# A change to a kernel

A Trainium2 kernel in Tile. Each change is traced through the code before it is run; then its result is given, and at the end why.

## The inputs

From the reference program:

~~~python
D_MODEL = 1024
BATCH = 1
SEQ = 512
DEPTH = 2
GRID_W = 64
CTX_LEN = 256
N_AB_LAYERS = (DEPTH + 1) // 2
N_C_LAYERS = DEPTH // 2
RW_HEADS = 8
RW_HEAD_DIM = 64
RW_DIM = RW_HEADS * RW_HEAD_DIM
DECAY_LORA = 64
ICLR_LORA = 64
GATE_LORA = 128
RW_COLS = 3 * RW_DIM + 2 * DECAY_LORA + 2 * ICLR_LORA + GATE_LORA
RW_SPLITS = (RW_DIM, 2 * RW_DIM, 3 * RW_DIM, 3 * RW_DIM + DECAY_LORA, 3 * RW_DIM + 2 * DECAY_LORA,
             3 * RW_DIM + 2 * DECAY_LORA + ICLR_LORA, 3 * RW_DIM + 2 * DECAY_LORA + 2 * ICLR_LORA)
LN_X_EPS = 64e-5
MLA_HEADS = 8
MLA_NOPE = 64
MLA_ROPE = 32
MLA_V = 64
MLA_QK = MLA_NOPE + MLA_ROPE
MLA_Q_RANK = 384
MLA_KV_RANK = 256
MLA_COLS = MLA_Q_RANK + MLA_KV_RANK + MLA_ROPE
AB_IN = RW_COLS + MLA_COLS
AB_OUT = RW_DIM + MLA_HEADS * MLA_V
GQA_HEADS = 16
GQA_KV_HEADS = 4
GQA_HEAD_DIM = 64
GQA_IN = (GQA_HEADS + 2 * GQA_KV_HEADS) * GQA_HEAD_DIM
N_EXPERTS = 16
N_GROUPS = 4
EXPERTS_PER_GROUP = N_EXPERTS // N_GROUPS
TOP_K = 2
~~~

The reference program's inputs, by name, type and shape:

~~~text
x: float32 [1, 512, 1024]
c: float32 [1, 1024]
ctx: float32 [1, 256, 1024]
c_ctx: float32 [1024]
ada_w: float32 [2, 1024, 6144]
ada_b: float32 [2, 6144]
norm1_g: float32 [2, 1024]
norm2_g: float32 [2, 1024]
ab_w_in: float32 [1, 1024, 2592]
ab_w_out: float32 [1, 1024, 1024]
rw_mu: float32 [1, 1920]
rw_w0: float32 [1, 2, 512]
rw_w2: float32 [1, 2, 64, 512]
rw_a0: float32 [1, 2, 512]
rw_a2: float32 [1, 2, 64, 512]
rw_k_k: float32 [1, 512]
rw_k_a: float32 [1, 512]
rw_r_k: float32 [1, 8, 64]
rw_g2: float32 [1, 128, 512]
rw_ln_w: float32 [1, 512]
rw_ln_b: float32 [1, 512]
mla_g_qa: float32 [1, 384]
mla_w_q_up: float32 [1, 384, 768]
mla_g_kva: float32 [1, 256]
mla_w_kv_up: float32 [1, 256, 1024]
mla_g_q: float32 [1, 96]
mla_g_k: float32 [1, 96]
gqa_w_in: float32 [1, 1024, 1536]
gqa_w_out: float32 [1, 1024, 1024]
gqa_g_q: float32 [1, 64]
gqa_g_k: float32 [1, 64]
router_w: float32 [1024, 16]
router_b: float32 [16]
moe_w_gate: float32 [2, 16, 1024, 256]
moe_w_up: float32 [2, 16, 1024, 256]
moe_w_down: float32 [2, 16, 256, 1024]
shared_w_gate: float32 [2, 1024, 256]
shared_w_up: float32 [2, 1024, 256]
shared_w_down: float32 [2, 256, 1024]
~~~

## The kernel

This version passes the check below. Parts that the changes do not touch are left out, as marked.

~~~python
import numpy as np
from contextlib import ExitStack, nullcontext
import concourse.bass as bass
import concourse.tile as tile
from concourse import mybir
# ... lines 6 to 12 stand in the diff
class Plan:
    ENG={'tensor':'PE','vector':'DVE','scalar':'ACT','gpsimd':'POOL','sync':'SP'}
    class Eng:
        def __init__(self,plan,name): self.plan,self.name,self.real=plan,name,getattr(plan.nc,name)
        def __getattr__(self,m):
            f=getattr(self.real,m)
            if not callable(f): return f
            def call(*a,**k):
                if not self.plan.on: return f(*a,**k)
# ... lines 22 to 32 stand in the diff
        self.tc,self.nc,self.on=tc,nc,False
        for n in self.ENG: setattr(self,n,Plan.Eng(self,n))
# ... lines 35 to 41 stand in the diff
        ps,pn=x.ap[0]; ps=max(ps,1); p0=x.offset//ps; f0=x.offset%ps
        m=np.zeros(1,np.int64)
        for s,n in x.ap[1:]: m=(m[:,None]+s*np.arange(n)[None,:]).ravel() if s else m
        m=np.unique(m)+f0; lo=int(m.min()); b=np.zeros(int(m.max())-lo+1,np.uint8); b[m-lo]=1
        return x.tensor.name,p0,p0+pn,int.from_bytes(np.packbits(b,bitorder='little').tobytes(),'little')<<lo
    def keep(self,eng,m,f,a,k):
        isap=lambda x: hasattr(x,'tensor') and hasattr(x,'ap')
        outs=[]; ins=[]
        items=[(str(i),x) for i,x in enumerate(a)]+list(k.items())
        for n,x in items:
            if not isap(x): continue
            (outs if n in ('0','out','accum_out') else ins).append(x)
        i=len(self.ops); deps=set(); mmul=m in ('matmul','transpose') and eng=='tensor'; dma=m=='dma_start'
        for x,w in [(x,False) for x in ins]+[(x,True) for x in outs]:
            if dma and x.tensor.name.startswith('in_'): continue
            if x.ap[0][0]==0 or (dma and not self.onchip(x)): nm,p0,p1,mk=x.tensor.name,0,1,1
            else: nm,p0,p1,mk=self.area(x)
            if not self.onchip(x): self.dram.add(nm)
            R=self.acc.setdefault(nm,[])
            for (j,q0,q1,mj,wj,pej) in R:
                if (w or wj) and not (w and wj and dma and nm in self.dram) and p0<q1 and q0<p1 and ((mk&mj) or (mmul and w and wj and pej)): deps.add(j)
            R.append((i,p0,p1,mk,w,mmul))
            if nm in self.prev:
                deps.update(self.users.get(self.prev[nm],()))
            self.users.setdefault(nm,set()).add(i)
        deps.discard(i)
        lh=k.get('lhsT'); sh=None
        if mmul:
            l=lh if lh is not None else a[1]; sh=(l.ap[0][1],)
        o=outs[0]; n=1
        for s,c in o.ap[1:]: n*=c
        nin=1
        if ins:
            for s,c in ins[0].ap[1:]: nin*=c
        op=dict(i=i,eng=eng,m=m,f=f,a=a,k=k,deps=deps,seg=SEG[0],n=n,nin=nin,p=o.ap[0][1],sh=sh,out=o.tensor.name,psum=any(self.inpsum(x) for x in ins+outs))
        op['t']=self.cost(op); self.ops.append(op)
        return Plan.Later(op)
    class Later:
        def __init__(self,op): self.op=op
        @property
        def ins(self): return self
    def onchip(self,x): return x.space!=DRAM
# ... lines 84 to 90 stand in the diff
            if o['p']==32: return c*0.4
            return c*(0.34 if k==64 and n>64 else 1.0)
        if e=='vector':
            if 'scan' in m: return 0.1+n*0.0022
# ... lines 95 to 101 stand in the diff
        for s,c in o['a'][1].ap: b*=c
        row=4*min(self.row(x) for x in o['a'][:2])
        return b/(3.4e5 if row>=2048 else 2.4e5 if row>=1024 else 1e5)
# ... lines 105 to 110 left out
    def stop(self):
        self.on=False; ops=self.ops; N=len(ops)
        G=[]; gi=[0]*N; last=None
        for o in ops:
            key=(o['seg'],o['m'],o['sh'],o['n']) if o['eng']=='tensor' else None
            if key and last and last[0]==key and len(G[last[1]])<32 and not any(d>G[last[1]][0] and gi[d]!=last[1] for d in o['deps']): G[last[1]].append(o['i']); gi[o['i']]=last[1]; continue
            gi[o['i']]=len(G); G.append([o['i']])
# ... lines 118 to 125 stand in the diff
        order=[]; st=[k for k in range(len(G)) if nd[k]==0]; c=nd[:]
        while st:
            k=st.pop(); order.append(k)
# ... lines 129 to 131 left out
        assert len(order)==len(G),'groups wait for each other'
        bl=[0.0]*len(G)
        for k in reversed(order): bl[k]=lat[k]+max((bl[s] for s in succ[k]),default=0.0)
        import heapq
        ready={e:[] for e in self.ENG}; fut=[]; free={e:0.0 for e in self.ENG}; dfree=0.0; c=nd[:]; at=[0.0]*len(G); out=[]
        for k in range(len(G)):
            if c[k]==0: heapq.heappush(ready[eng[k]],(-bl[k],k))
        now=0.0; done=0; wake=[]
        while done<len(G):
            for e in self.ENG:
                while free[e]<=now and ready[e]:
# ... lines 143 to 149 stand in the diff
            if fut: nx.append(fut[0][0])
            while wake and wake[0]<=now: heapq.heappop(wake)
            if wake: nx.append(wake[0])
            if not nx: break
            now=max(now,min(nx))
            while fut and fut[0][0]<=now:
                _,k=heapq.heappop(fut)
                for s in succ[k]:
                    c[s]-=1
                    if c[s]==0: heapq.heappush(ready[eng[s]],(-bl[s],s))
        assert done==len(G)
        self.made=now; self.busy={e:sum(t[k] for k in range(len(G)) if eng[k]==e) for e in self.ENG}
        with self.tc.manual_schedule():
            for k in out:
                for i in G[k]: o=ops[i]; o['f'](*o['a'],**o['k'])
        self.ops=[]
MAGIC=0x5f3759df
def rsqrt(nc,sp,x,n,scale,eps,name,bufs=2,e=None):
    e=e or nc.vector
    v=sp.tile([128,n],F32,name=name+"v",bufs=bufs); y=sp.tile([128,n],F32,name=name+"y",bufs=bufs); t=sp.tile([128,n],F32,name=name+"t",bufs=bufs)
    nc.vector.tensor_scalar(v,x,scale,eps,op0=ALU.mult,op1=ALU.add)
    nc.vector.tensor_scalar(y.bitcast(I32),v.bitcast(I32),1,None,op0=ALU.logical_shift_right)
    nc.vector.tensor_scalar(y.bitcast(I32),y.bitcast(I32),-1,MAGIC,op0=ALU.mult,op1=ALU.add)
    for _ in range(3):
        e.tensor_tensor(t,y,y,ALU.mult)
        if e is nc.gpsimd:
            e.tensor_tensor(t,t,v,ALU.mult); e.tensor_scalar(t,t,-0.5,1.5,op0=ALU.mult,op1=ALU.add); e.tensor_tensor(y,t,y,ALU.mult)
        else:
            e.scalar_tensor_tensor(t,t,-0.5,v,op0=ALU.mult,op1=ALU.mult); e.scalar_tensor_tensor(y,t,1.5,y,op0=ALU.add,op1=ALU.mult)
# ... lines 179 to 187 stand in the diff
    def chm(nm): return both(nm,"chm",2)
    LM=[]; TP=[]; TQ=[]; TR=[]; Lb=[]; Tb=[]; RG={}
    def ring(nm,sh,n):
        R=RG.setdefault(nm,[[],0]); i=R[1]%n; R[1]+=1
        if i==len(R[0]): R[0].append((sa if sp is None else sp).tile(sh,F32,name=f"{nm}{i}"))
        return R[0][i]
    Dend=[None,None]; U_={}; seen=set()
    HS=[slice(0,64),slice(64,128)]
    win=lambda w,d: (w,[1,0,5,4,3,2][w])[d]
    chunk=lambda w,d,ci: (ci if d==0 else 1-ci)
    def addy(ps,ch):
        yv=y[:,:,ch*64:ch*64+64]; pv=ps
        if ch in seen: nc.vector.tensor_tensor(yv,pv,yv,ALU.add)
        else: nc.scalar.copy(yv,pv); seen.add(ch)
    def slots(bk,h,c,hp):
        return bk[HS[h],c,hp,h:h+2].rearrange("p a b -> p (a b)")
    def prep(w,d):
        sp=sa; pre=U_.setdefault(w,[])
        wn=win(w,d); t0=wn*128; V=nc.vector
        rkk=sp.tile([128,3,2,4,64],F32,name="rkk",bufs=1)
        nc.sync.dma_start(rkk,K['rkk'][:,:,wn*2:wn*2+2].rearrange("a p c h t -> p a c h t"))
        r,k,kk=rkk[:,0],rkk[:,1],rkk[:,2]
        T4=lambda nm,tag=None: sp.tile([128,2,4,64],F32,tag=tag or nm,name=nm,bufs=1)
        sgw=sp.tile([128,2,4,65],F32,tag="sg",name="sg",bufs=1); sg=vw(sgw,[[261,2],[65,4],[1,64]]); nc.vector.memset(vw(sgw,[[196,2],[65,4]],64),0.0)
        a=T4("a"); lora=((K['w2'],K['tw1'],K['w0h'],sg,d,big("psw")),(K['a2'],K['a1'],K['a0h'],a,1-d,big("psa")))
        for hp in range(4):
# ... lines 214 to 220 stand in the diff
        edge=lambda t,i: vw(t,[[65,4]],(0,324)[i])
        Dw=sp.tile([128,4],F32,name="Dw",bufs=4); De=sp.tile([128,4],F32,name="De",bufs=4)
        wide=lambda t,o,c=None,p=None: vw(t if p is None else t[p],[[260,2],[65,4],[1,64]] if c is None else [[65,4],[1,64]],o+260*(c or 0))
        nc.scalar.activation(E,Z,AF.Exp,scale=CDEC)
        En=T4("En"); nc.scalar.activation(En,wide(Z,1-d),AF.Exp,scale=-CDEC)
        nc.scalar.activation(Dw,edge(Z,d),AF.Exp,scale=-CDEC); nc.scalar.activation(De,edge(Z,1-d),AF.Exp,scale=CDEC)
        if Dend[d] is not None: V.tensor_tensor(Dw,Dw,Dend[d],ALU.mult)
        Dend[d]=De
        f1=lambda t: t.rearrange("p c h t -> p (c h t)")
        bb=T4("bb"); V.scalar_tensor_tensor(f1(bb),f1(a),1.0,f1(kk),op0=ALU.add,op1=ALU.mult)
        kd=T4("kd","sg")
        for hp in range(4): nc.scalar.activation(kd[:,:,hp,:],a[:,:,hp,:],AF.Identity,scale=K['ka2'][:,hp:hp+1],bias=K['ka1'][:,hp:hp+1])
        V.tensor_tensor(kd,kd,k,ALU.mult)
        ar=ring("AR",[128,2,3,4,64],6); bk=ring("BK",[128,2,4,3,64],2)
        for h,hs in enumerate(HS): V.scalar_tensor_tensor(ar[hs,:,h],kk[hs],-2.0,wide(E,d,None,hs),op0=ALU.mult,op1=ALU.mult)
        V.tensor_tensor(ar[:,:,2],r,wide(E,1-d),ALU.mult)
        V.tensor_tensor(bk[:,:,:,0],bb,En,ALU.mult)
        nc.scalar.copy(bk[:,:,:,2],bk[:,:,:,0])
        V.tensor_tensor(bk[:,:,:,1],kd,En,ALU.mult)
        q=T4("q","bb")
        V.tensor_tensor(q,r,kd,ALU.mult)
        psb=big("psb")
        for hp in range(4):
            nc.tensor.matmul(psb[32*hp:32*hp+32,0,:],lhsT=K['hselrk'][:,hp,:],rhs=q[:,:,hp,:],start=True,stop=True,skip_group_check=True,tile_position=(0,32*hp))
        V.tensor_tensor(bon[:,t0:t0+128],psb[:,0,:],bon[:,t0:t0+128],ALU.add)
        pre.append((wn,ar,bk,Dw))
        yield
# ... lines 248 to 280 left out
    def tload(w,ci,adr):
# ... lines 282 to 285 left out
        nc.vector.tensor_tensor(f(Ts),f(Ts),LM[0][HS[ci]],ALU.mult)
        nc.vector.memset(vw(Ts,[[17,16]]),1.0)
    def tinv(w):
        Ts=U_.pop((w,'T')); tmp=ring("tmp",[128,512],1); M=ring("tm",[128,64],1); V=nc.vector
        for q in (1,2):
            nr=3-q
            tv=vw(tmp,[[4,4],[q,nr],[1,q]])
            V.tensor_tensor(tv,vw(Ts,[[68,4],[16,nr],[0,q]],(q+1)*16+q),vw(Ts,[[68,4],[0,nr],[1,q]],q*16),ALU.mult)
            o=vw(Ts,[[68,4],[16,nr],[1,q]],(q+1)*16); V.tensor_tensor(o,o,tv,ALU.add)
        yield
        for n in (4,8):
            for i in range(8//n):
                o=i*136; t3=vw(tmp,[[n*n,n],[n,n],[1,n]]); m=vw(M,[[n,n],[1,n]])
                V.tensor_tensor(t3,vw(Ts,[[16,n],[0,n],[1,n]],o+16*n),vw(Ts,[[0,n],[1,n],[16,n]],o),ALU.mult)
                V.tensor_reduce(m,t3,mybir.AxisListType.X,ALU.add)
                V.tensor_tensor(t3,vw(Ts,[[16,n],[0,n],[1,n]],o+17*n),vw(M,[[0,n],[1,n],[n,n]]),ALU.mult)
                V.tensor_reduce(vw(Ts,[[16,n],[1,n]],o+16*n),t3,mybir.AxisListType.X,ALU.add)
            yield
        for ci in range(2):
            nc.sync.dma_start(blocks(TR[ci]),Ts[HS[ci]])
            for h,hs in enumerate(HS):
                nc.sync.dma_start(TQ[ci][hs,0:4],half(TR[ci],h,0,4)); nc.sync.dma_start(TP[ci][hs,4:8],half(TR[ci],h,4,4))
        yield
    def tmat(w,ci):
        Ad=U_[w,ci][0]; P,Q=TP[ci],TQ[ci]; f=lambda t: t.rearrange("p a b -> p (a b)")
        Aoff=sp.tile([128,2,4,2,64],F32,name="Aoff",bufs=1); ZZ=Aoff.rearrange("p d a b t -> p (d a b t)").rearrange("p (i d a t) -> p i d a t",i=2,d=2,a=4)
        for d in range(2): nc.vector.tensor_tensor(Aoff[:,d],vw(Ad[:,d],[[64,4],[0,2],[1,64]]),vw(K['moff'][d],[[0,4],[64,2],[1,64]]),ALU.mult)
        nc.vector.transpose(f(P[:,0:4]),f(Q[:,0:4])); nc.vector.transpose(f(Q[:,4:8]),f(P[:,4:8]))
        psG=bigm("psG")
        for d in range(2): mm(psG[:,d],lambda h,hp: Aoff[:,d,hp,h,:],lambda h,hp: Q[:,4*d+hp,:])
        L=Lb[0]
        for h,hs in enumerate(HS): nc.scalar.copy(L[hs,:,:,h],psG[hs])
        z=lambda d,hp: P[:,4*d+hp,:]; T=Tb[ci]; td=P.rearrange("p (d h) t -> p d h t",d=2)
# ... lines 319 to 330 stand in the diff
        nxs=U_.get((w+ci,1-ci,'S')); cs=[chunk(w,d,ci) for d in range(2)]
        if w+ci==0:
            for h,hs in enumerate(HS): nc.vector.memset(su[hs,:,h,0],0.0)
        psX=chm("cX")
        for d in range(2): mm(psX[:,d],lambda h,hp: pre[d][1][:,cs[d],h,hp,:],lambda h,hp: su[:,d,h,0,hp,:])
        X=sp.tile([128,2,4,64],F32,name="X",bufs=1); nc.scalar.copy(X,psX)
        yield
        psU=chm("cU")
        for d in range(2): mm(psU[:,d],lambda h,hp: T[:,d,hp,h,:],lambda h,hp: X[:,d,hp,:])
        for h,hs in enumerate(HS): nc.scalar.copy(su[hs,:,h,1],psU[hs])
        yield
        if nxs is not None:
            psS=chm("cS")
            for d in range(2):
                for hp in range(4):
                    for h,hs in enumerate(HS):
                        nc.tensor.matmul(psS[hs,d,hp,:],lhsT=bkt[:,d,hp,64*h:64*h+64],rhs=su[:,d,h,1,hp,:],start=True,stop=False,skip_group_check=True)
                        nc.tensor.matmul(psS[hs,d,hp,:],lhsT=ident[:,hs],rhs=su[:,d,h,0,hp,:],start=False,stop=True,skip_group_check=True)
            for h,hs in enumerate(HS):
                if ci==0: nc.scalar.copy(nxs[hs,:,h,0],psS[hs])
                else:
                    for d in range(2): nc.vector.tensor_tensor(nxs[hs,d,h,0],psS[hs,d],vw(U_[w+1][d][3][hs],[[1,4],[0,64]]),ALU.mult)
        psY=chm("cY")
        for h,hs in enumerate(HS):
            for i in range(8): d,hp=divmod(i,4); nc.tensor.matmul(psY[hs,d,hp,:],lhsT=su[hs,d,h,0,hp,:],rhs=pre[d][1][hs,cs[d],2,hp,:],start=i==0,stop=False,skip_group_check=True)
            for i in range(8): d,hp=divmod(i,4); hy=nc.tensor.matmul(psY[hs,d,hp,:],lhsT=su[:,d,h,1,hp,:],rhs=rb[:,d,h,hp,:],start=False,stop=True,skip_group_check=True)
# ... lines 357 to 359 left out
    def steps(j):
        w,ci=divmod(j,2)
        u=units(w,ci)
        if ci==0:
            yield next(u); yield next(u)
            yield from prep(w,1)
            yield from u
        elif w+1<W:
            yield next(u); yield next(u)
            yield from prep(w+1,0)
            yield from u
        else: yield from u
    def rwout(w,room):
# ... lines 373 to 377 left out
        sg=sp.tile([128,128],F32,name="sgw",bufs=2); nc.sync.dma_start(sg,K['sgd'][:,s])
        ps=ps_("rm"); nc.tensor.matmul(ps,lhsT=K['bo64'],rhs=yv,start=True,stop=True)
# ... lines 380 to 382 left out
        ps=ps_("rv")
        for q in range(4): nc.tensor.matmul(ps[32*q:32*q+32,0:128],lhsT=K['hs64'],rhs=sq[:,128*q:128*q+128],start=True,stop=True,skip_group_check=True,tile_position=(0,32*q))
        r=rsqrt(nc,sp,ps[:,0:128],128,1.0,64e-5,"ror",2)
        ps=ps_("rr")
# ... lines 387 to 389 left out
        for q in range(4): nc.scalar.activation(d[:,128*q:128*q+128],d[:,128*q:128*q+128],AF.Identity,scale=lnw[:,q:q+1],bias=lnb[:,q:q+1])
        ps=ps_("rb")
# ... lines 392 to 395 left out
        ps=ps_("rg")
        for q in range(4): nc.tensor.matmul(ps[:,128*q:128*q+128],lhsT=g2[:,128*q:128*q+128],rhs=sg,start=True,stop=True)
# ... lines 398 to 401 left out
        return (A[:,0:512],A[:,512:1024],B[:,0:512],B[:,512:1024]),lambda nm: big(nm).rearrange("p a b -> p (a b)"),sp
    def outs(ws,room):
        for w in ws: yield from rwout(w,room)
# ... lines 405 to 415 stand in the diff
        yield from merge(tmat(0,0),steps(2))
        for j in range(N):
            g=[chain(*divmod(j,2))]
            if j+1<N: g.append(then(*([tinv(j//2+1)] if j%2 else []),tmat(*divmod(j+1,2))))
            if j+3<N: g.append(steps(j+3))
            if j in FI: g.append(outs(FI[j],spare))
            yield from merge(*g[::-1])
    def early(ps):
        nonlocal psum
        psum=ps; lm=sa.tile([128,256],F32,name="lm"); LM.append(lm); l3=lm.rearrange("p (a b) -> p a b",a=16)
        nc.gpsimd.memset(lm,1.0); nc.gpsimd.affine_select(l3,l3,[[1,16],[-1,16]],ALU.is_ge,0.0,base=0,channel_multiplier=0)
        TP.append(sa.tile([128,8,64],F32,name="TP0")); nc.gpsimd.memset(TP[0],0.0)
        for i in range(2):
# ... lines 429 to 435 stand in the diff
        for L,nm,n in ((Lb,"L",1),(Tb,"T",2)): L.extend(sp.tile([128,2,4,2,64],F32,name=f"{nm}{len(L)}") for _ in range(n))
        for t in Lb+Tb: nc.gpsimd.memset(t,0.0)
        return thread(),tail
    return early,body
def merge(*gs):
    live=[[g,1.0,0.0] if not isinstance(g,tuple) else [g[0],float(g[1]),0.0] for g in gs]
    while live:
        t=min(live,key=lambda x: x[2])
        SEG[0]+=1
        try: next(t[0]); t[2]+=1.0/t[1]
        except StopIteration: live.remove(t)
        yield
def run_all(g):
    for _ in g: pass
class Lazy(dict):
    def __missing__(self,k):
        self[k]=self.make[k](); return self[k]
def masks():
# ... lines 454 to 462 left out
    out['ident']=np.eye(128,dtype=np.float32)
# ... lines 464 to 500 left out
def consts():
# ... lines 502 to 504 left out
    hs=np.zeros((128,32),np.float32)
# ... lines 506 to 523 left out
    K.ident=K.c['ident']
# ... lines 525 to 531 left out
        ps=pp()
# ... lines 533 to 544 left out
def ada_steps(nc,tc,K,lgs,D,sp,pp,last):
# ... lines 546 to 549 left out
    for i,(l,g,k,h) in enumerate(todo):
# ... lines 551 to 553 left out
        with tc.issue_after(last()) if last() is not None else nullcontext():
            for c in range(4):
                nc.tensor.matmul(ps[32*c:32*c+32,256*h:256*h+256],lhsT=K.sc[:,k,:],rhs=w[:,256*c:256*c+256],start=k+h==0,stop=k==7,skip_group_check=True,tile_position=(0,32*c))
        if i+2<len(todo): q.append(load(*todo[i+2]))
        yield
        if k+h==8:
            nc.vector.tensor_tensor(r,ps,r,ALU.add)
            pt=pp.tile([128,512],F32,tag="psa",name="pta",bufs=1)
            for j in range(4): nc.tensor.transpose(pt[:,128*j:128*j+128],r[:,128*j:128*j+128],K.ident)
            nc.scalar.copy(K.fm[l][:,16*g:16*g+16,:].rearrange("p (q j) c -> p q j c",q=4),
# ... lines 564 to 571 left out
def norm_T(tc,nc,K,A,B,tiles,seg,hi,lo,lf,pp):
    def tr():
        for k in range(8):
            for (c,t0,n) in seg:
                ps=pp()
                for j in range(n): nc.tensor.transpose(ps[:,128*j:128*j+128],tiles[t0+j][:,128*k:128*k+128],K.ident)
                (nc.scalar.copy if n>2 else nc.vector.tensor_copy)(lf[:,k,128*t0:128*(t0+n)],ps[:,:128*n])
    def mod():
        for k in range(8):
            for (c,t0,n) in seg:
                s=slice(128*t0,128*(t0+n))
                nc.scalar.activation(lf[:,k,s],lf[:,k,s],AF.Identity,scale=A()[:,k,c:c+1],bias=B()[:,k,c:c+1])
            split(nc,hi[:,k],lo[:,k],lf[:,k],nc.vector.tensor_copy,nc.vector.tensor_tensor)
            yield k
    return tr,mod
FB=3; LF=8; NQ=2
# ... lines 588 to 593 stand in the diff
        LT=slice(256,768); CX=slice(0,256); FT=(12,13,14,4,5,6,7,0,1,2,3,8,9,10,11)
        def load3(src,v=lambda t: t):
            w=v(sw.tile([128,8,128],F32,name="w",bufs=FB)); nc.sync.dma_start(w,src)
            W=[v(sw.tile([128,8,128],F32R,name="w"+x,bufs=FB)) for x in "hl"]; split(nc,*W,w,nc.scalar.copy,nc.vector.tensor_tensor)
# ... lines 598 to 600 left out
            return [[x[:,k] for x in W] for k0,n in ((0,3),(3,3),(6,2))
                    for W in (load3(D['w_mla'][half,:,k0:k0+n,:],lambda t: t.rearrange("p a b -> p (a b)")[:,:336*n].rearrange("p (k c) -> p k c",c=336)),) for k in range(n)]
        def inproj(W,p1,p2,ks):
            for ps,sl,n in ((p1,LT,512),(p2,CX,256)):
# ... lines 605 to 611 stand in the diff
            xn=[sx.tile([128,1024],F32,name=f"xn{i}") for i in range(6)]
            for i in range(6): nc.sync.dma_start(xn[i],D['xin'][128*i:128*i+128,:])
            xss=sx.tile([128,6],F32,name="xss")
            for i,x in enumerate(xn):
                nc.scalar.activation(xT.rearrange("p a b -> p (a b)")[:,1024*i:1024*i+1024],x,AF.Square,accum_out=xss[:,i:i+1])
            r=rsqrt(nc,sx,xss,6,1.0/1024,EPS,"xr",1)
            for i,x in enumerate(xn):
                if i%2: nc.scalar.activation(x,x,AF.Copy,scale=r[:,i:i+1])
                else: nc.vector.tensor_scalar(x,x,r[:,i:i+1],None,op0=ALU.mult)
            tr,mod=norm_T(tc,nc,K,lambda:A,lambda:B,xn,[(1,2,4),(0,0,2)],hi,lo,xT,pp)
            tr()
            last=ada(tc,nc,K,0,[0],D,ring,pq,sx)
            mkAB(nc,K,K.gp,0,1,8,0)
            A,B=K.AB[0,1]
            with tc.issue_after(last.ins): head=[(ft,load(ft),pp(),pp()) for ft in FT[:3]]
            for k in mod():
                for _,w,p1,p2 in head: inproj(w,p1,p2,(k,))
        with tc.tile_pool(reuse_waits="tile",name="fry",bufs=1) as sy:
            mu1=sy.tile([128,15],F32,name="mu1"); nc.vector.tensor_scalar(mu1,K.p['mu'],-1.0,1.0,op0=ALU.mult,op1=ALU.add)
            kh=sy.tile([128,4],F32,name="kh"); nc.vector.tensor_scalar(kh,K.p['kk'],0.5,None,op0=ALU.mult)
            muh=sy.tile([128,15],F32,name="muh"); nc.vector.tensor_scalar(muh,K.p['mu'],0.5,None,op0=ALU.mult)
            for fi,ft in enumerate(FT):
                if fi<3: _,_,p1,p2=head[fi]
                else:
                    W=load(ft); p1=pp(); p2=pp(); inproj(W,p1,p2,range(8))
                if fi==LF:
                    for t,n in ((w2,'w2'),(a2,'a2')): nc.sync.dma_start(t,D[n])
                pb=sy.tile([128,771],F32,name="pb",bufs=2)
                nc.gpsimd.memset(vw(pb,[[257,2]]),0.0); nc.gpsimd.memset(pb[:,770:771],0.0)
                nc.scalar.copy(pb[:,258:770],p1); nc.scalar.copy(pb[:,1:257],p2[:,:256])
                s=sy.tile([128,769],F32,name="s",bufs=2); nc.gpsimd.tensor_tensor(s,pb[:,0:769],pb[:,2:771],ALU.add)
                m=sy.tile([128,769],F32,name="m",bufs=2)
# ... lines 644 to 646 left out
                if ft>=12:
                    dst,fn=((tw1,AF.Tanh),(a1,AF.Copy),(None,AF.Sigmoid))[ft-12]
                    if dst is not None:
# ... lines 650 to 653 left out
                elif ft>=8:
                    hp=ft-8
                    for a,t0,n in segs: nc.scalar.dma_start(vD[:,hp,t0:t0+n],a)
                    Vs=sy.tile([128,6,2,64],F32,name="Vs",bufs=2)
                    for w0,wn,mo in ((0,2,0),(2,4,257)):
                        ps=pq()
                        for j in range(wn): nc.tensor.transpose(ps[:,128*j:128*j+128],m[:,mo+128*j:mo+128*j+128],K.ident)
                        for c in range(2):
                            for h in range(2):
                                o=Vs[64*h:64*h+64,w0:w0+wn,c,:]
                                i_=ps[64*c:64*c+64].rearrange("p (w x) -> p w x",x=128)[:,0:wn,64*h:64*h+64]
                                (nc.vector.tensor_copy if h else nc.scalar.copy)(o,i_)
                    nc.sync.dma_start(Vd[:,:,hp,:],Vs.rearrange("p w c i -> p (w c) i"))
                else:
                    hp=ft%4; ty=0 if ft<4 else 1
                    for a,t0,n in segs: nc.sync.dma_start(rkk[ty,:,t0//64:(t0+n)//64,hp,:],a.rearrange("p (c t) -> p c t",t=64))
                    if ty==1:
                        kq=K.p['kk'][:,hp:hp+1]
                        sq=sy.tile([128,769],F32,name="sq",bufs=2)
                        nc.scalar.activation(sq,m,AF.Square,scale=kq)
                        rn=sy.tile([128,769],F32,name="rn",bufs=2)
                        for c0,n in ((0,512),(512,257)):
                            ps=pq(); nc.tensor.matmul(ps[:,:n],lhsT=K.c['bones'],rhs=sq[:,c0:c0+n],start=True,stop=True)
                            nc.scalar.activation(rn[:,c0:c0+n],ps[:,:n],AF.Sqrt,bias=K.eps[:,1:2])
                        nc.vector.reciprocal(rn,rn)
                        nc.vector.scalar_tensor_tensor(rn,m,kh[:,hp:hp+1],rn,op0=ALU.mult,op1=ALU.mult)
                        for a,b,t0,n in ((0,256,0,256),(257,769,256,512)):
# ... lines 681 to 686 stand in the diff
                    for i in range(6):
                        ps=pq(); j=0
                        for k in range(8):
                            for a,b in ((hi,0),(hi,1),(lo,0)):
                                nc.tensor.matmul(ps[:,:336],lhsT=a[:,k,128*i:128*i+128],rhs=W[k][b],start=j==0,stop=j==23); j+=1
                        o=sy.tile([128,336],F32,name="pmo",bufs=2); nc.scalar.copy(o,ps[:,:336])
                        jk=sy.tile([128,336],F32,name="pmj",bufs=1)
# ... lines 694 to 700 stand in the diff
            nc.vector.tensor_tensor(K.ms[:,:,0:2],K.rq,K.rq,ALU.mult)
        pw.__exit__(None,None,None)
KB=3
MIXK=(4,5,6,0,1,2,3,7)
def rope_tables():
    half=8; out={}
    pos=np.arange(512); rc=np.stack([pos//64,pos%64])
    for nm,d in (('m',32),('g',64)):
        hh=d//4
        inv=(np.float32(10000.0)**(-np.arange(hh,dtype=np.float32)/np.float32(hh))).astype(np.float32)
# ... lines 711 to 717 left out
def pack_mid(I):
    f=np.float32; A=lambda x: np.ascontiguousarray(x,dtype=f); o={}
# ... lines 720 to 729 left out
def attention(nc,K,sp,psc,ppt,ppv,qt,prep,keys,v,nh,jobs,oT):
# ... lines 731 to 739 left out
            nm=sp.tile([128,1],F32,name="nm",bufs=8); i1=nc.vector.tensor_reduce(nm,ps[:,:n],X,ALU.max,negate=True)
# ... lines 741 to 746 left out
    def values(h,q0,nq,nk,PR):
# ... lines 748 to 755 left out
        T=turn(0); yield
        for kt in range(nk):
            N=turn(kt+1) if kt<nk-1 else None
# ... lines 759 to 769 left out
    def first(i,out):
# ... lines 771 to 785 left out
def mla(tc,nc,K,D,pm,oT,tail,mid):
    with tc.tile_pool(reuse_waits="tile",name="ml",bufs=1,side="right") as sp:
# ... lines 788 to 792 left out
        with tc.tile_pool(reuse_waits="tile",name="mlu",bufs=1) as su, tc.tile_pool(reuse_waits="tile",name="ro2",bufs=1,side="right") as sr, tc.tile_pool(reuse_waits="tile",name="mlp",bufs=1,space=PSUM) as pp_:
            pp=lambda nm,n: pp_.tile([128,512],F32,name=nm,bufs=n)
# ... lines 795 to 797 left out
            W={}
# ... lines 799 to 805 left out
            CS={}
            for nm,o in (('q',0),('k',128)):
                cg=su.tile([128,4,32],F32,name="cg"+nm); nc.gpsimd.tensor_tensor(cg,rp[:,:,0:32],vw(mg,[[0,4],[1,32]],o+64),ALU.mult)
                sg=su.tile([128,4,32],F32,name="sg"+nm); nc.gpsimd.tensor_tensor(sg,rp[:,:,32:64],vw(mg,[[0,4],[1,32]],o+96),ALU.mult)
# ... lines 810 to 813 left out
            def tile_(i):
                lat=i>=2; p=ps_[i]
# ... lines 816 to 847 left out
                for nm,x,o,n,dst in (('q',qf,64,8,qf),('k',p,640,1,kr)):
                    cg,sg,gr=CS[nm]; st=96 if n==8 else 0; xr=x[:,:,64:96] if n==8 else pr; dr=xr if n==8 else kr
# ... lines 850 to 867 left out
        with tc.tile_pool(reuse_waits="tile",name="mla",bufs=1) as sa, tc.tile_pool(reuse_waits="tile",name="msc",bufs=2,space=PSUM) as psc, tc.tile_pool(reuse_waits="tile",name="mpt",bufs=2,space=PSUM) as ppt, tc.tile_pool(reuse_waits="tile",name="mpv",bufs=2,space=PSUM) as ppv:
# ... lines 869 to 878 left out
            def prep(h,q0,nq,j):
                if (h,j)==(2,0): go(K.late)
                qh,ql=[sa.tile([96,256],F32R,name="q"+x,bufs=3) for x in "hl"]; kh,kl=kd[h]
                turned(qt,0,h,q0,nq,qh,ql,slice(0,128*nq)); yield
                def passes(qi):
                    s=slice(128*(qi-q0),128*(qi-q0)+128)
                    return [(qh[:,s],kh),(qh[:,s],kl),(ql[:,s],kh)]
                return passes
# ... lines 887 to 890 left out
def outload(nc,D,wname,sw):
    def load(u):
        P=[]
        for k2 in range(4):
            w=sw.tile([128,2,512],F32,name="w",bufs=2); nc.sync.dma_start(w,D[wname][u,:,2*k2:2*k2+2])
            P.append([sw.tile([128,2,512],F32R,name="w"+y,bufs=4) for y in "hl"]); split(nc,*P[-1],w,nc.scalar.copy,nc.vector.tensor_tensor)
# ... lines 897 to 925 left out
    for T in (6,4):
# ... lines 927 to 947 left out
def moe_rows(nc,K,D,l,make,cs):
    g=make("n"); nc.scalar.dma_start(g,bass.AP(tensor=D['n2row'].tensor,offset=D['n2row'].offset+1024*l,ap=[[0,128],[1,1024]]))
    R={}
    for c in cs:
        R[c]=[]
        for n,v in (("A",4),("B",3),("G",5)):
            t=make(f"{n}{c}"); rowb(nc,K,t.rearrange("p (a b) -> p a b",a=2),l,v,c); R[c].append(t)
        nc.vector.scalar_tensor_tensor(R[c][0],R[c][0],1.0,g,op0=ALU.add,op1=ALU.mult)
    return R
def moe_norm(nc,K,D,l,xs,streams,AB,h2d,sc,sp,pq):
    T=len(xs); st={}
    def first():
        rw=sp.tile([128,8,16],F32,name="rw"); nc.scalar.dma_start(rw,D['rw']); A,B=K.AB[l,2]
        ps=pq("prk",1); id4=K.ident; cs=sorted(AB); n=len(cs)
# ... lines 962 to 994 left out
def raw(nc,pool,src,tag="w",n=6):
    R=[]
# ... lines 997 to 1000 left out
def moe(tc,nc,K,D,l,xs,streams,AB,sc,wr,shared,S,N,h2d,Yd,wtab,side,free,pp,done,ahead):
    T=len(xs); NF=NE+S; NB=NF+MAXO
    with ExitStack() as st:
        pool=lambda nm,**k: st.enter_context(tc.tile_pool(reuse_waits="tile",name=nm+str(l),bufs=1,**k))
        sp,sw,sx=[pool(n,side=side) for n in ("mo","mw","mx")]
# ... lines 1006 to 1014 left out
        def load(R,n=0,first=False):
            P=[]
            for j,w in enumerate(R): P.append([sw.tile([128,1024],F32R,name="w"+y,bufs=8) for y in "hl"]); split(nc,*P[-1],w,nc.scalar.copy,(nc.gpsimd if (j<n if first else j>=6-n) else nc.vector).tensor_tensor)
            return P
        def mm(ps,a,b,first,last):
            for n,(x,y) in enumerate(((a[0],b[0]),(a[0],b[1]),(a[1],b[0]))): nc.tensor.matmul(ps,lhsT=x,rhs=y,start=first and n==0,stop=last and n==2)
# ... lines 1021 to 1031 left out
        def ffn(xT,P,emit,mid=lambda: None,hold=()):
# ... lines 1033 to 1050 left out
        def chain(items,plain,begin=lambda: None,at=None,hold=()):
# ... lines 1052 to 1054 left out
            for j,(_,ready) in enumerate(items):
                P,emit,end=ready(); now=xT
# ... lines 1057 to 1065 left out
        with tc.tile_pool(reuse_waits="tile",name=f"mr{l}",bufs=1) as sr:
            R=lambda nm,*sh: sr.tile([128,*sh],F32,name=nm)
# ... lines 1068 to 1095 left out
            hsel=V.tensor_tensor(sel[:,0:T],EE[:,0],EE[:,1],ALU.add)
# ... lines 1097 to 1109 left out
            io=C['io'][:,0:16]; nb=R("nb",16); nc_=sr.tile([128,16,T-1],F32,tag="gt",name="nc"); V.tensor_tensor(nc_,vw(cnt,[[1,16],[0,T-1]]),vw(C['nth'],[[0,16],[1,T-1]]),ALU.is_gt)
            V.tensor_reduce(nb,nc_,X,ALU.add)
            on=R("on",16); V.memset(on,1.0); pos=io; base=io; nl=nb; thr=None
            if S:
                hv=R("hv",16); V.memset(hv,0.0); V.tensor_scalar(hv[:,NS:16],cnt[:,NS:16],128.0,None,op0=ALU.is_gt)
                ch=R("ch",16); V.tensor_tensor_scan(ch,on,hv,0.0,ALU.mult,ALU.add)
                pos=R("pos",16); V.scalar_tensor_tensor(pos,ch,2.0,io,op0=ALU.mult,op1=ALU.subtract)
                V.tensor_scalar(pos,pos,ch[:,15:16],15.0,op0=ALU.subtract,op1=ALU.add); V.tensor_tensor(pos,pos,hv,ALU.mult)
                V.tensor_tensor(ch,io,ch,ALU.subtract); V.tensor_tensor(pos,pos,ch,ALU.add)
                base=R("base",16); V.tensor_scalar(base,pos,float(16-S),0.0,op0=ALU.subtract,op1=ALU.max); V.tensor_tensor(base,base,pos,ALU.add)
                V.scalar_tensor_tensor(hv,pos,float(16-S),hv,op0=ALU.is_ge,op1=ALU.mult)
                nl=R("nl",16); V.tensor_tensor(nl,nb,hv,ALU.subtract)
                thr=R("thr",16); V.tensor_scalar(thr,hv,128.0,128.0,op0=ALU.mult,op1=ALU.add)
            end=R("end",16); V.tensor_tensor_scan(end,on,nl,0.0,ALU.mult,ALU.add)
# ... lines 1124 to 1162 left out
        def share(i,end=lambda: None):
# ... lines 1164 to 1203 left out
                        s=slice(512*u,512*u+512); po=pp("py",2); nc.tensor.matmul(po,lhsT=oh,rhs=y[:,s],start=True,stop=True)
# ... lines 1205 to 1213 left out
        def put_on(j):
            nonlocal W,P
            with tc.issue_after(seen[HP].ins) if j<2 else nullcontext(),tc.issue_after(K.evac.ins) if j<2 else nullcontext(): P=load(W,PP if j==0 else PL if j==1 else P0 if S else P1,j==0)
            W=fetch(j+1)
# ... lines 1218 to 1226 left out
        W=wr[3] if len(wr)>2 else fetch(0)
# ... lines 1228 to 1234 left out
        def first():
# ... lines 1236 to 1252 left out
def gpart(nc,D,wr,u):
    R=[]
    for k2 in range(4):
        R.append(wr.tile([128,2,512],F32,tag="w",name="wg",bufs=6)); nc.sync.dma_start(R[-1],D['w_g'][u,:,2*k2:2*k2+2])
    return R
def gqa(tc,nc,K,D,xs,rn,wr,W2,oT,room,mid):
    X=mybir.AxisListType.X
    with tc.tile_pool(reuse_waits="tile",name="gq",bufs=1) as sp:
        qt=sp.tile([128,4,16,64],F32,name="qt"); kt_=sp.tile([128,6,4,64],F32,name="kt"); vv=sp.tile([128,6,4,64],F32,name="vv")
        with tc.tile_pool(reuse_waits="tile",name="gu",bufs=1) as su, tc.tile_pool(reuse_waits="tile",name="gp",bufs=5,space=PSUM) as pp_:
# ... lines 1263 to 1266 left out
            CS={}
            for nm,o in (('q',0),('k',128)):
                cg=su.tile([128,4,64],F32,name="cg"+nm); nc.gpsimd.tensor_tensor(cg,rp[:,:,0:64],vw(gg,[[0,4],[1,64]],o),ALU.mult)
                sg=su.tile([128,4,64],F32,name="sg"+nm); nc.gpsimd.tensor_tensor(sg,rp[:,:,64:128],vw(gg,[[0,4],[1,64]],o+64),ALU.mult)
                CS[nm]=(cg,sg)
            def load(R,n=4):
                P=[]
                for j,w in enumerate(R):
                    P.append([su.tile([128,2,512],F32R,name="w"+y,bufs=5) for y in "hl"]); split(nc,*P[-1],w,nc.scalar.copy,(nc.vector if j<n else nc.gpsimd).tensor_tensor)
                return P
            def project(u,i,P):
                lat=i>=2; ps=pp_.tile([128,512],F32,name="ps"); j=0
# ... lines 1279 to 1300 left out
            P=[]
# ... lines 1302 to 1331 left out
            for u in (0,1):
                P=load(gpart(nc,D,wr,u))
                if u:
                    R=room(); pt=lambda: pp_.tile([128,512],F32,name="pt",bufs=3)
# ... lines 1336 to 1338 left out
        with tc.tile_pool(reuse_waits="tile",name="gat",bufs=1) as sa, tc.tile_pool(reuse_waits="tile",name="gsc",bufs=2,space=PSUM) as psc, tc.tile_pool(reuse_waits="tile",name="gpt",bufs=2,space=PSUM) as ppt, tc.tile_pool(reuse_waits="tile",name="gpv",bufs=2,space=PSUM) as ppv:
# ... lines 1340 to 1342 left out
            def prep(h,q0,nq,j):
                if h not in qd: yield from queries_of(h,[sa.tile([128,512],F32R,name=f"qs{y}",bufs=2) for y in range(2)],pt)
                if (h,j)==(2,0):
                    with tc.issue_after(K.late[0].ins),tc.issue_after(K.late[1].ins): mid()
                ka,kb=kv[h//4]; q=qd[h]
                return lambda qi: [(q[:,128*(qi-2):128*(qi-2)+128],ka),(q[:,128*(qi-2):128*(qi-2)+128],kb)]
# ... lines 1349 to 1351 left out
    I={k:np.asarray(v) for k,v in I.items()}
# ... lines 1353 to 1355 left out
def program(tc,D,out):
    nc=Plan(tc,tc.nc)
    with tc.tile_pool(reuse_waits="tile",name="g",bufs=1) as gp, tc.tile_pool(reuse_waits="tile",name="dr",bufs=1,space=DRAM) as dp:
# ... lines 1359 to 1366 left out
        def pool(nm,side='left',**k):
            p=tc.tile_pool(reuse_waits="tile",name=nm,bufs=1,side=side,**k); return p,p.__enter__()
        close=lambda p: p.__exit__(None,None,None)
        py,gy=pool("gy"); y=gy.tile([128,4,768],F32,tag="y",name="y")
        p4,g4=pool("g4"); tw1=g4.tile([128,768],F32,name="tw1"); a1=g4.tile([128,768],F32,name="a1"); w2=g4.tile([128,512],F32,name="w2"); a2=g4.tile([128,512],F32,name="a2")
        c=K.c; RW=[]; pd,dp2=pool("rwd",space=DRAM); dp2=nc.pool(dp2)
        def early(psum):
            po,gro=pool("ro","right")
            bon=gro.tile([128,768],F32,name="bon"); nc.gpsimd.memset(bon,0.0)
            ro=gro.tile([128,1024],F32,name="roc"); nc.sync.dma_start(ro[:,0:512],D['sel2']); nc.sync.dma_start(ro[:,512:1024],D['g2'])
            bo=gro.tile([128,160],F32,name="bo64")
            for o,n,m in ((0,'bones',128),(128,'hsel',32)): nc.vector.tensor_scalar(bo[:,o:o+m],c[n],1.0/64,None,op0=ALU.mult)
            pa,sa=pool("rwa","right"); sa=nc.pool(sa)
            ph=sa.tile([128,24],F32,name="ph")
            for o,n,cc,x,z in ((0,'w0',8,0.5,0.0),(8,'a0',8,0.5,0.0),(16,'ka',4,0.5,0.0),(20,'ka',4,-0.5,1.0)):
                nc.vector.tensor_scalar(ph[:,o:o+cc],K.p[n],x,z,op0=ALU.mult,op1=ALU.add)
            hs=sa.tile([128,4,32],F32,name="hs"); nc.vector.tensor_tensor(hs,vw(K.c['hsel'],[[0,4],[1,32]]),vw(K.p['rk'],[[1,4],[0,32]]),ALU.mult)
            Q=dict(dp=dp2,rkk=rkk,Vd=Vd,tw1=tw1,a1=a1,w2=w2,a2=a2,w0h=ph[:,0:8].rearrange("p (d h)->p d h",d=2),a0h=ph[:,8:16].rearrange("p (d h)->p d h",d=2),
                ka2=ph[:,16:20],ka1=ph[:,20:24],hselrk=hs,ident=K.ident,smask=c['smask'],moff=[c['moff0'],c['moff1']],mstr=[c['mstr0'],c['mstr1']],minc=[c['minc0'],c['minc1']],
                vD=vD,sgd=sgd,lnw=K.p['lnw'],lnb=K.p['lnb'],sel2=ro[:,0:512],g2=ro[:,512:1024],bo64=bo[:,0:128],hs64=bo[:,128:160])
            first,body=rwkv(tc,nc,Q,y,bon,sa); RW.extend((po,pa,Q,body)); return first(psum)
        front(tc,nc,K,D,rkk,vD,pm,Vd,sgd,(tw1,a1,w2,a2),early); po,pa,Q,body=RW
        with tc.tile_pool(reuse_waits="tile",name="rwp",bufs=1) as sp, tc.tile_pool(reuse_waits="tile",name="rwps",bufs=1,space=PSUM) as pp:
            sp,pp=nc.pool(sp),nc.pool(pp); main,tail=body(sp,pp); nc.start()
# ... lines 1391 to 1395 left out
        W=[]
# ... lines 1397 to 1410 left out
        with tc.tile_pool(reuse_waits="tile",name="op",bufs=1) as sp:
# ... lines 1412 to 1433 left out
        p5,pw,oT,load,W=o1
        pr,gr=pool("wr1"); pr2,gr2=pool("mq1"); pt1,tg=pool("gt1"); ga=gates(nc,K,1,[1],tg); mo=moe_rows(nc,K,D,1,lambda n: gx.tile([128,1024],F32,tag={"n":"x0","A1":"mG0","B1":"x1","G1":"mG1"}[n],name="l"+n),(1,)); sc=gr.tile([128,4,4,4],F32,name="sc1")
        pn,nm=pool("nm1"); np1,npp1=pool("nmp1",space=PSUM); pq=lambda n,b: npp1.tile([128,512],F32,name=n,bufs=b)
        with tc.tile_pool(reuse_waits="tile",name="og",bufs=1) as sp:
# ... lines 1438 to 1454 left out
~~~

## The check

Each version is built for the chip and then run in the instruction-level simulator with its race detector on. The run must end, and the outputs must be finite and agree with the reference within bounds. A version can fail by a data race, a semaphore race, a deadlock, NaN or inf, wrong values, a read of memory that it has not written, or a refusal by the build. The simulator fills memory that was never written with NaN and refuses most reads of bytes that still belong to an earlier tile. Tile gives a tile its slot at its first write; tiles of one tag take their slots in the order in which the code first writes them, while other ready work may be reordered; a deadlock over slots is found when the kernel is built.

## Change 1, to the kernel above

~~~diff
--- before.py
+++ after.py
@@ -6,7 +6,7 @@
 F32=mybir.dt.float32; F32R=mybir.dt.float32r; I32=mybir.dt.int32
 AF=mybir.ActivationFunctionType; ALU=mybir.AluOpType
 PSUM=bass.MemoryType.PSUM; DRAM=bass.MemoryType.DRAM; SEG=[0]
-UE=3000; FI={9:(0,1),10:(3,)}; TL=((2,),(4,5))
+FI={9:(0,1),10:(3,4)}; TL=((2,),(5,))
 CDEC=float(np.exp(np.float64(-0.5)))
 def vw(ap, dims, off=0):
     return bass.AP(tensor=ap.tensor, offset=ap.offset+off, ap=[list(ap.ap[0])]+[list(d) for d in dims])
@@ -22,11 +22,11 @@
                 return self.plan.keep(self.name,m,f,a,k)
             return call
     class Pool:
-        def __init__(self,plan,pool): self.plan,self.pool=plan,pool
+        def __init__(self,plan,pool,bufs): self.plan,self.pool,self.bufs=plan,pool,bufs
         def tile(self,shape,dt,**k):
             t=self.pool.tile(shape,dt,**k)
             if self.plan.on:
-                key=(id(self),k.get('tag') or k['name']); R=self.plan.slots.setdefault(key,[]); R.append(Plan.tid(t)); n=k.get('bufs',1)
+                key=(id(self),k.get('tag') or k['name']); R=self.plan.slots.setdefault(key,[]); R.append(Plan.tid(t)); n=k.get('bufs',self.bufs)
                 if len(R)>n: self.plan.prev[R[-1]]=R[-1-n]
             return t
     def __init__(self,tc,nc):
@@ -35,7 +35,7 @@
     def __getattr__(self,n): return getattr(self.nc,n)
     @staticmethod
     def tid(x): return x.tensor.name
-    def pool(self,p): return Plan.Pool(self,p)
+    def pool(self,p,bufs=1): return Plan.Pool(self,p,bufs)
     def start(self): self.on=True; self.ops=[]; self.slots={}; self.prev={}; self.acc={}; self.users={}; self.dram=set()
     @staticmethod
     def area(x):
@@ -84,7 +84,7 @@
     def inpsum(self,x): return x.space==PSUM
     def cost(self,o):
         e,n,m=o['eng'],o['n'],o['m']
-        if m=='dma_start': return 0.06 if e=='sync' else 1.0
+        if m=='dma_start': return 0.06 if e=='sync' else 0.53
         if e=='tensor':
             if m=='transpose': return 0.109 if n>=128 else 0.07
             k=o['sh'][0]; c=0.072 if n<=64 else n*0.00168
@@ -95,7 +95,7 @@
             if m=='tensor_reduce': return 0.08+o['nin']*0.0012
             if m in ('tensor_scalar','tensor_copy','memset') and not o['psum']: return 0.08+n*0.0007
             return 0.1+n*0.00115
-        if e=='scalar': return 0.22+n*0.00076
+        if e=='scalar': return (0.3 if o['psum'] or m=='copy' else 0.38)+n*0.00055 if n>16 else 0.2
         return 0.9+n*0.002
     def wire(self,o):
         b=4
@@ -118,8 +118,8 @@
             if key: last=(key,len(G)-1)
         deps=[set(gi[d] for i in g for d in ops[i]['deps'])-{k} for k,g in enumerate(G)]
         eng=[ops[g[0]]['eng'] for g in G]; dma=[ops[g[0]]['m']=='dma_start' for g in G]
-        t=[sum(ops[i]['t'] for i in g) for g in G]; SEM=0.07
-        lat=[(2.2+self.wire(ops[g[0]])) if dma[k] else t[k]+(0.1 if eng[k]=='tensor' else 0)+SEM for k,g in enumerate(G)]
+        t=[sum(ops[i]['t'] for i in g) for g in G]; SEM=0.07; LAT=dict(sync=2.4,gpsimd=3.0)
+        lat=[(LAT[eng[k]]+self.wire(ops[g[0]])) if dma[k] else t[k]+(0.1 if eng[k]=='tensor' else 0)+SEM for k,g in enumerate(G)]
         succ=[[] for _ in G]; nd=[len(d) for d in deps]
         for k,d in enumerate(deps):
             for x in d: succ[x].append(k)
@@ -143,7 +143,7 @@
                     _,k=heapq.heappop(ready[e]); done+=1; out.append(k); at[k]=now
                     free[e]=now+t[k]; heapq.heappush(wake,free[e])
                     if dma[k]:
-                        b=self.wire(ops[G[k][0]]); dfree=max(dfree,now)+b; end=dfree+2.2
+                        b=self.wire(ops[G[k][0]]); dfree=max(dfree,now)+b; end=dfree+LAT[eng[k]]
                     else: end=now+lat[k]
                     heapq.heappush(fut,(end,k))
             nx=[]
@@ -179,9 +179,9 @@
     return y
 def rwkv(tc, nc, K, y, bon, sa):
     ident=K['ident']; W=6; NS=4; sp=pp=None; psum=None; last=[None]
-    def mm(ps,l,r):
+    def mm(ps,l,r,first=True):
         for hp in range(4):
-            for h,hs in enumerate(HS): last[0]=nc.tensor.matmul(ps[hs,hp,:],lhsT=l(h,hp),rhs=r(h,hp),start=True,stop=True,skip_group_check=True).ins
+            for h,hs in enumerate(HS): last[0]=nc.tensor.matmul(ps[hs,hp,:],lhsT=l(h,hp),rhs=r(h,hp),start=first,stop=True,skip_group_check=True).ins
     def big(nm): return psum(nm) if pp is None else pp.tile([128,4,128],F32,tag="big",name=nm,bufs=4)
     def both(nm,tag,n): return pp.tile([128,2,4,64],F32,tag=tag,name=nm,bufs=n)
     def bigm(nm): return both(nm,"bigm",1)
@@ -214,7 +214,7 @@
             for wt,x,_,_,g,ps in lora: nc.tensor.matmul(ps[:,hp,:],lhsT=wt[64*g:64*g+64,hp*128:(hp+1)*128],rhs=x[64*g:64*g+64,t0:t0+128],start=True,stop=True)
         for _,_,bias,o,_,ps in lora:
             for hp in range(4): nc.scalar.activation(o[:,:,hp,:],ps[:,hp,:].rearrange("p (c t) -> p c t",c=2),AF.Tanh,scale=0.5,bias=bias[:,d,hp:hp+1])
-        V.tensor_scalar(sg,sg,0.5,0.5,op0=ALU.mult,op1=ALU.add)
+        nc.scalar.activation(sg,sg,AF.Copy,scale=0.5,bias=0.5)
         Z=sp.tile([128,2,4,65],F32,name="Z0",bufs=1); E=sp.tile([128,2,4,65],F32,name="E0",bufs=1)
         for v,op in (((-1,259),ALU.subtract if d else ALU.add),((1,260),ALU.add if d else ALU.subtract)):
             V.tensor_tensor_scan(vw(Z,[[v[0],260]],v[1]),K['smask'],vw(sgw,[[v[0],260]],v[1]),0.0,ALU.mult,op)
@@ -319,12 +319,13 @@
         yield
         for i in range(3):
             psX=bigm("psX")
-            for d in range(2): mm(psX[:,d],lambda h,hp: L[:,d,hp,h,:],lambda h,hp: z(d,hp))
+            if i==2: nc.tensor.matmul(psX.rearrange("p d a t -> p (d a t)"),lhsT=ident,rhs=f(P),start=True,stop=False,skip_group_check=True)
+            for d in range(2): mm(psX[:,d],lambda h,hp: L[:,d,hp,h,:],lambda h,hp: z(d,hp),i<2)
             if i<2:
                 Z=ZZ[:,i]; nc.vector.tensor_tensor(Z,psX,td,ALU.add); z=lambda d,hp,Z=Z: Z[:,d,hp,:]
                 yield
             else:
-                for h,hs in enumerate(HS): nc.vector.tensor_tensor(T[hs,:,:,h],psX[hs],td[hs],ALU.add)
+                for h,hs in enumerate(HS): nc.scalar.copy(T[hs,:,:,h],psX[hs])
         yield
     def chain(w,ci):
         _,rb,bkt=U_.pop((w,ci)); su=U_.pop((w,ci,'S')); T=Tb[ci]; pre=U_[w]
@@ -405,11 +406,6 @@
     def tail(room): return merge(*[outs(ws,room) for ws in TL])
     def then(*gs):
         for g in gs: yield from g
-    def urgent(g,n):
-        while True:
-            with tc.high_priority(offset=n): x=next(g,g)
-            if x is g: return
-            yield
     def thread():
         N=2*W
         vload(0,0); vload(0,1)
@@ -429,7 +425,7 @@
             TR.append(K['dp'].tile([64,16,129],F32,name=f"tdr{i}"))
             for h,hs in enumerate(HS): nc.sync.dma_start(half(TR[i],h,0,8),TP[0][hs])
         TQ.append(sa.tile([128,8,64],F32,name="TQ0")); TP.append(sa.tile([128,8,64],F32,name="TP1")); TQ.append(sa.tile([128,8,64],F32,name="TQ1"))
-        yield from urgent(then(prep(0,0),steps(0),steps(1),tinv(0)),UE)
+        yield from then(prep(0,0),steps(0),steps(1),tinv(0))
     def body(s,p):
         nonlocal sp,pp
         sp,pp=s,p
@@ -588,6 +584,7 @@
 def front(tc,nc,K,D,rkk,vD,pm,Vd,sgd,lora,early):
     tw1,a1,w2,a2=lora
     with tc.tile_pool(reuse_waits="tile",name="fr",bufs=1) as sp, tc.tile_pool(reuse_waits="tile",name="frp",bufs=8-NQ,space=PSUM) as pp_, tc.tile_pool(reuse_waits="tile",name="frq",bufs=NQ,space=PSUM) as pq_:
+        pp_,pq_=nc.pool(pp_,8-NQ),nc.pool(pq_,NQ)
         pp=lambda: pp_.tile([128,512],F32,name="ps")
         pq=lambda: pq_.tile([128,512],F32,name="psq")
         hi=sp.tile([128,8,768],F32R,name="hhi"); lo=sp.tile([128,8,768],F32R,name="hlo")
@@ -605,7 +602,7 @@
                 for k in ks:
                     for j,(a,b) in enumerate(((W[0],hi),(W[0],lo),(W[1],hi))):
                         nc.tensor.matmul(ps[:,:n],lhsT=a[:,k,:],rhs=b[:,k,sl],start=k+j==0,stop=k==7 and j==2)
-        pw=tc.tile_pool(reuse_waits="tile",name="frw",bufs=1); sw=pw.__enter__()
+        pw=tc.tile_pool(reuse_waits="tile",name="frw",bufs=1); sw=nc.pool(pw.__enter__())
         with tc.tile_pool(reuse_waits="tile",name="frx",bufs=1) as sx:
             ring=lambda sh,nm: sx.tile(sh,F32,tag="adaw",name=nm,bufs=5)
             xT=sx.tile([128,8,768],F32,name="xT")
@@ -681,6 +678,7 @@
                             nc.sync.dma_start(rkk[2,:,t0//64:(t0+n)//64,hp,:],rn[:,a:b].rearrange("p (c t) -> p c t",t=64))
         WL=wlat(0)
         with tc.tile_pool(reuse_waits="tile",name="frz",bufs=1) as sy:
+            sy=nc.pool(sy)
             def latent():
                 for half in range(2):
                     W=WL if half==0 else wlat(1)
@@ -694,7 +692,7 @@
                         for a,b,c in (((0,336,0),) if half==0 else ((0,48,1),(48,304,2),(304,336,3))): nc.scalar.activation(jk[:,a:b],o[:,a:b],AF.Square,accum_out=K.ms[:,i,c:c+1])
                         nc.sync.dma_start(pm[128*i:128*i+128,336*half:336*half+336],o)
                         yield
-            run_all(merge(latent(),early(lambda nm: pp().rearrange("p (a b) -> p a b",a=4))))
+            nc.start(); run_all(merge(latent(),early(lambda nm: pp().rearrange("p (a b) -> p a b",a=4)))); nc.stop()
             t=sy.tile([128,6,2],F32,name="mst"); nc.vector.tensor_tensor(t[:,:,0],K.ms[:,:,0],K.ms[:,:,1],ALU.add); nc.vector.tensor_scalar(t[:,:,1],K.ms[:,:,2],1.5,None,op0=ALU.mult)
             r=rsqrt(nc,sy,t.rearrange("p i c -> p (i c)"),12,1.0/384,EPS,"rqa",1)
             nc.vector.tensor_copy(K.rq.rearrange("p i c -> p (i c)"),r)
~~~

### Trace

**Step 1. Hunks.**
- Constants: `UE` goes. `FI` at 10 gains window 4 and `TL` loses it.
- `Plan.Pool` and `pool()` take a default `bufs`.
- Cost hunks: ACT formula, non-sync DMA issue cost, and `LAT` indexed by engine.
- `mm` gains `first`, used as `start=`.
- `prep`: the affine on `sg` moves from VectorE to ScalarE.
- `tmat`: for i==2, an identity matmul seeds `psX` (tag `bigm`, one bank). The two `T` writes become ScalarE copies.
- `urgent` is removed, and the `early` generator is plain.
- `front`: `pp_` (6 bufs), `pq_` (2), `sw` and `sy` are wrapped. `nc.start()`/`nc.stop()` surround `latent()` merged with `early`.

**Step 2. FI/TL.** The windows are 0,1 | 3,4 | 2 | 5, all six once. Window 4 is forward at w=4, and backward at w=3, since `[1,0,5,4,3,2][3]` is 4. Chains for w=4 are j=8 and 9, so at j=10 both contributions to `y` and both `prep` additions to `bon` are already traced. Closed.

**Step 3. Default bufs.** Both PSUM rings in `front` are tiled without `bufs`. `k.get('bufs',self.bufs)` now yields 6 and 2, matching the real pools. Other wrapped pools have bufs=1 and explicit `bufs` where rings are used. Closed.

**Step 4. LAT.** `LAT[eng[k]]` is evaluated only for DMA groups, and its keys are sync and gpsimd. Is a ScalarE DMA planned anywhere? The `nc.scalar.dma_start` to `vD` runs before `start()`. The printed lines of `latent`, `prep`, `tinv` and `early` use sync. Some lines of `rwout` and of the loaders are left out and are not guessed at.

**Step 5. `sg` affine.** `activation(sg,sg,AF.Copy,scale=0.5,bias=0.5)` computes 0.5x+0.5, as before. `sg` excludes column 64 of each 65, which keeps its zero. SBUF in and out is legal on ScalarE.

**Step 6. Seeded psX.** `psX` is 2·4·64 = 512 fp32, one bank. The identity matmul has K=128, M=128, N=512 with start=True, so it clears and sets bits on all four quadrants and every column. Then 16 matmuls with `start=False` add. `f(P)` runs over (a b), index 4d+hp, the same order as `psX`'s (d a t). Could the planner move the seed after an adder? `keep` has `(mmul and w and wj and pej)`, so TensorE writes to one tensor that share partitions depend in order. The value is P + L·Z, what VectorE added before. `T[hs,:,:,h]` receives `psX[hs]` with equal shapes. `f` is local to `tmat`, with pattern `"p a b -> p (a b)"`, correct for a [128,8,64] tile. Closed.

**Step 7. What the plan knows at `nc.start()` in `front`.** `start()` sets `slots={}`, `prev={}`, `acc={}`. Just before it, `WL=wlat(0)` ran with `on` false. `wlat` calls `load3` for `(0,3),(3,3),(6,2)`: three calls. Each tiles `"w"`, `"wh"` and `"wl"` with `bufs=FB`, and FB=3. So WL's three `wh` and three `wl` tiles occupy all three slots of each tag, and none is in `slots`: `Pool.tile` records only `if self.plan.on`.

**Step 8. Who still reads WL?** In `latent`, half 0 uses `W=WL`. For i=0..5 it issues 24 matmuls reading every `W[k][b]`. Those are inside the plan, deferred. Then half 1 calls `wlat(1)`: three further tiles per tag, now recorded. Each ring R reaches length 3, and `if len(R)>n` with n=3 is never true, so `prev` stays empty for them. Does `acc` supply an edge? It is keyed by tensor name, and the new tiles are distinct tensors, so the names differ. Hence no edge joins half 0's matmuls to the `split` writes of `wlat(1)`.

**Step 9. Does the plan really reverse them?** The DMA into new `w` has no dependency: its old readers are the pre-start splits. It costs 0.06 to issue and about 2.4 plus the wire time. The `nc.scalar.copy` of the split into `wh` is then ready after some microseconds. Half 0's group for i=0 is 24 matmuls at 336·0.00168 ≈ 0.56, about 13.5; six groups come to about 81. The loop is greedy: `while free[e]<=now and ready[e]` starts any ready op on an idle engine. ACT would have to be saturated with higher-priority work for about 80 units to hold the copy back. `early` is a chain through DMAs, TensorE and VectorE, and leaves gaps on ACT. The splits therefore land in `out` before ACT's later `pmo` copies of half 0.

**Step 10. What that order means for slots.** `stop()` replays `out` under `manual_schedule()`. On ACT, the write of new `wh` needs the slot of WL's first `wh`, freed only after its last reader, half 0's i=5 matmuls. Those write a `psq` tile from `pq_`, which has 2 buffers. Tile i=5 needs i=3's released, and its reader is `nc.scalar.copy(o,ps[:,:336])`, placed on ACT behind the split copy. The cycle is: ACT split waits for PE i=5, PE i=5 waits for ACT's `pmo` copy of i=3, and that copy stands behind the split. Even if only i=3's copy preceded the split, i=4 and i=5 would need just the copies of i=2 and i=3. So safety requires the first split after i=3's copy, about 54 units in, which nothing enforces.

**Step 11. Could it be seen as a race instead?** Slots are granted by Tile on release by all accessors, so the early write is not let through over live bytes. It waits, and a slot deadlock is found at build.

**Step 12. Other rings.** Earlier `psq`/`ps` tiles had all their readers emitted before `start()`, so their lack of recording is harmless. `pmo` (2) and `pmj` (1) come from the wrapped `sy` inside the plan and are tracked. `K.ms` goes through `accum_out`, which counts as an output. Only WL straddles the start with readers still to come.

**Step 13. Weighing.** The arithmetic changes hold. The riskiest access is the `wlat(1)` split into `wh`/`wl` slots whose WL readers are planned without an edge. With a greedy plan the reversal is close to certain, and it closes a cycle through the two-deep `psq` ring. A deadlock at build is forecast; the remaining doubt is how the manual schedule treats a blocked slot and the unseen lines.

Verdict before the run: it deadlocks (chance of passing: 17 in 100).

### Result

The version deadlocked.

~~~text
DeadlockException: Deadlock detected!
Tile wh_1597 (needed by I-1695, InstTensorCopy from kernel.py::164) is waiting for a slot of tag 'wh' (without tag= or offset=, a tile's tag is its name) of pool 'frw' (bufs=3); all of that tag's slots are held by wh_1495, wh_1501, wh_1507.
Tile psq_1560 (needed by I-1733, InstMatmult from kernel.py::164) is waiting for a slot of tag 'psq' (without tag= or offset=, a tile's tag is its name) of pool 'frq' (bufs=2); all of that tag's slots are held by psq_1525, psq_1551.
If the tiles on a line above must be live at the same time, raise bufs= for their tag or give some of them another tag.
  line 1449, in kernel: with tile.TileContext(nc,schedule_with_timeline_sim=True) as tc:
~~~

## Trying a fix

Steps 7 to 10 found this fault. `wh_1597` asks for a slot while `wh_1495`, `wh_1501` and `wh_1507`, the three tiles of `WL`, hold all three of `frw`. The second line is the other half of the circle: `psq_1560` waits behind `psq_1525` and `psq_1551` in `frq`. The repair has to record pre-plan tiles.

~~~diff
--- before.py
+++ after.py
@@ -26,10 +26,9 @@
         def tile(self,shape,dt,**k):
             t=self.pool.tile(shape,dt,**k)
-            if self.plan.on:
-                key=(id(self),k.get('tag') or k['name']); R=self.plan.slots.setdefault(key,[]); R.append(Plan.tid(t)); n=k.get('bufs',self.bufs)
-                if len(R)>n: self.plan.prev[R[-1]]=R[-1-n]
+            key=(id(self),k.get('tag') or k['name']); R=self.plan.slots.setdefault(key,[]); R.append(Plan.tid(t)); n=k.get('bufs',self.bufs)
+            if len(R)>n: self.plan.prev[R[-1]]=R[-1-n]
             return t
     def __init__(self,tc,nc):
-        self.tc,self.nc,self.on=tc,nc,False
+        self.tc,self.nc,self.on=tc,nc,False; self.slots={}; self.prev={}
         for n in self.ENG: setattr(self,n,Plan.Eng(self,n))
     def __getattr__(self,n): return getattr(self.nc,n)
@@ -37,5 +36,5 @@
     def tid(x): return x.tensor.name
     def pool(self,p,bufs=1): return Plan.Pool(self,p,bufs)
-    def start(self): self.on=True; self.ops=[]; self.slots={}; self.prev={}; self.acc={}; self.users={}; self.dram=set()
+    def start(self): self.on=True; self.ops=[]; self.acc={}; self.users={}; self.dram=set()
     @staticmethod
     def area(x):
~~~

Each `wlat(1)` tile now has a `WL` tile as `prev`, and for `wh` and `wl` half 0's matmuls are its users, so the splits follow them and the circle opens. The same edge covers `Dw` and `De`, tiled in the first plan and read in the second. No space is added. The risks are a circle between groups through the new edges, a left-out wrapped tile without a name, and another fault that the deadlock hid, such as in the seeded sum. Chance of passing: 70 in 100.

The patched version passed the check.

The run confirms that recording every tile of the wrapped pools removes the deadlock; the patched version was not run on a chip. The patch cures the fault. "hold all three of `frw`" is too wide: the three tiles hold the slots of tag `wh`. Calling them WL's rests on likely name order. No run tested the extra edges for `Dw` and `De` alone.

## Why change 1 failed

The rule that decides the case comes from the code and the message: in the replay order, a writer that waits for a slot must not stand in its queue ahead of anything that the readers of the slot's present tile still wait for, nor ahead of such a reader on the same queue. Before the change, `latent()` and `early` ran outside any plan. Their instructions went straight to Tile, with no greedy order replayed under `manual_schedule()`, so no split was moved ahead of the readers it waits for.

On a chip. The build stops while the instructions are being ordered, so no program exists and nothing reaches a chip.

The trace in hindsight. The forecast of a deadlock was right. Steps 7 and 8 decided it, with step 10 closing the cycle.

Step 5 is false: "`sg` excludes column 64 of each 65". The view is `[[261,2],[65,4],[1,64]]` on chunks 260 apart, so chunk 0 leaves out column 64 and chunk 1 leaves out column 0. The memset at 64 and 260 zeroes exactly those.

Step 12 looks at the first start alone. `Dw` and `De`, tiled by `prep` in the first plan and read in the second, straddle the second start; the patched version records them too.

Step 10's pair, i=5 waiting for i=3, is likely not the one reported: the reported tile looks like the third, blocked by the first.

Step 9 rested on a guess about gaps on ScalarE. The deadlock bears out that a split went too early, and the pass of the patched version bears out that the missing slot edge was the cause.

To carry over. When a planner that reorders instructions is switched on around new code, list the ring tiles allocated before it starts and read after it. Check that its slot bookkeeping covers them, since the next tile of that tag otherwise gets no edge to their readers.
